# A change to a kernel

A Trainium2 kernel in Tile for eight cores. Each change is traced through the code before it is run; then its result is given, and at the end why.

## The reference

~~~python
import jax, jax.numpy as jnp
from jax import lax
import numpy as np
D_MODEL = 1024
BATCH = 1
SEQ = 1024
DEPTH = 1
DEC_BATCH = 1
DEC_SEQ = 512
PAST_LEN = 128
MIX_WIDTH = D_MODEL
HEAD_DIM = 64
D_FOURIER = MIX_WIDTH // 2
D_LRU = MIX_WIDTH - D_FOURIER
N_FOURIER_HEADS = D_FOURIER // HEAD_DIM
N_LRU_HEADS = D_LRU // HEAD_DIM
D_IN = D_FOURIER + 2 * D_LRU
CONV_WIDTH = 4
CONV_PAD_LEFT = 2
CONV_PAD_RIGHT = CONV_WIDTH - 1 - CONV_PAD_LEFT
LRU_C = 8.0
D_FF = 4 * D_MODEL
N_MOD = 6
EPS = 1e-6
kernel_name = "hybrid_fnet_rglru_adaln_encoder"
def rms_norm(x, g):
    xf = x.astype(jnp.float32)
    y = xf * lax.rsqrt(jnp.mean(xf * xf, axis=-1, keepdims=True) + EPS)
    return (y * g.astype(jnp.float32)).astype(x.dtype)
def fourier_mixer(u, w_f):
    b, s, _ = u.shape
    uh = u.reshape(b, s, N_FOURIER_HEADS, HEAD_DIM).astype(jnp.float32)
    f = jnp.fft.fft2(uh, axes=(1, 3), norm="ortho").real.astype(u.dtype)
    y = jnp.einsum("bshd,hde->bshe", f, w_f)
    return y.reshape(b, s, D_FOURIER)
def centred_depthwise_conv(u, w, bias):
    s = u.shape[1]
    up = jnp.pad(u, ((0, 0), (CONV_PAD_LEFT, CONV_PAD_RIGHT), (0, 0)))
    out = bias
    for k in range(CONV_WIDTH):
        out = out + up[:, k:k + s, :] * w[k]
    return out
def _lru_combine(e1, e2):
    a1, b1 = e1
    a2, b2 = e2
    return a1 * a2, a2 * b1 + b2
def rglru_direction(x, w_r, b_r, w_i, b_i, lam, reverse):
    b, s, _ = x.shape
    xh = x.reshape(b, s, N_LRU_HEADS, HEAD_DIM)
    r = jax.nn.sigmoid(jnp.einsum("bshd,hde->bshe", xh, w_r) + b_r).reshape(b, s, D_LRU)
    i = jax.nn.sigmoid(jnp.einsum("bshd,hde->bshe", xh, w_i) + b_i).reshape(b, s, D_LRU)
    log_a = -LRU_C * r * jax.nn.softplus(-lam)
    a = jnp.exp(log_a)
    mult = jnp.sqrt(jnp.maximum(-jnp.expm1(2.0 * log_a), 0.0))
    bx = mult * (i * x)
    _, h = lax.associative_scan(_lru_combine, (a, bx), axis=1, reverse=reverse)
    return h
def bidirectional_rglru(u, w_rg, b_rg, w_ig, b_ig, lam):
    uf = u.astype(jnp.float32)
    w_rg = w_rg.astype(jnp.float32); b_rg = b_rg.astype(jnp.float32)
    w_ig = w_ig.astype(jnp.float32); b_ig = b_ig.astype(jnp.float32)
    lam = lam.astype(jnp.float32)
    h_fwd = rglru_direction(uf, w_rg[0], b_rg[0], w_ig[0], b_ig[0], lam[0], reverse=False)
    h_bwd = rglru_direction(uf, w_rg[1], b_rg[1], w_ig[1], b_ig[1], lam[1], reverse=True)
    return (h_fwd + h_bwd).astype(u.dtype)
def encoder_layer(x, c, g_mix, g_mlp, w_mod, b_mod, w_in, w_fourier, conv_w, conv_b,
                  w_rgate, b_rgate, w_igate, b_igate, lru_lambda, w_out, w_ff1, w_ff2):
    mod = jax.nn.silu(c.astype(jnp.float32)) @ w_mod.astype(jnp.float32) + b_mod.astype(jnp.float32)
    mod = mod.astype(x.dtype)[:, None, :]
    shift1, scale1, gate1, shift2, scale2, gate2 = jnp.split(mod, N_MOD, axis=-1)
    h = rms_norm(x, g_mix) * (1.0 + scale1) + shift1
    z = h @ w_in
    u_f = z[..., :D_FOURIER]
    u_r = z[..., D_FOURIER:D_FOURIER + D_LRU]
    u_g = z[..., D_FOURIER + D_LRU:]
    y_f = fourier_mixer(u_f, w_fourier)
    u_c = centred_depthwise_conv(u_r, conv_w, conv_b)
    y_r = bidirectional_rglru(u_c, w_rgate, b_rgate, w_igate, b_igate, lru_lambda) * jax.nn.gelu(u_g)
    mix = jnp.concatenate([y_f, y_r], axis=-1) @ w_out
    x = x + gate1 * mix
    h = rms_norm(x, g_mlp) * (1.0 + scale2) + shift2
    ff = jnp.square(jax.nn.relu(h @ w_ff1)) @ w_ff2
    return x + gate2 * ff
def trunk(x, c, g_mix, g_mlp, w_mod, b_mod, w_in, w_fourier, conv_w, conv_b,
          w_rgate, b_rgate, w_igate, b_igate, lru_lambda, w_out, w_ff1, w_ff2, g_final):
    for l in range(DEPTH):
        x = encoder_layer(x, c, g_mix[l], g_mlp[l], w_mod[l], b_mod[l], w_in[l], w_fourier[l],
                          conv_w[l], conv_b[l], w_rgate[l], b_rgate[l], w_igate[l], b_igate[l],
                          lru_lambda[l], w_out[l], w_ff1[l], w_ff2[l])
    return rms_norm(x, g_final)
def setup_float32(seed: int = 0) -> dict:
    key = jax.random.key(0)
    ks = jax.random.split(key, 24)
    f32 = jnp.float32
    nrm = lambda k, shape, scale: (jax.random.normal(k, shape, f32) * scale).astype(f32)
    a0 = jax.random.uniform(ks[18], (DEPTH, 2, D_LRU), f32, 0.9, 0.999)
    return {
        "x_prompt": nrm(ks[0], (BATCH, SEQ, D_MODEL), 1.0),
        "x_sample": nrm(ks[1], (DEC_BATCH, DEC_SEQ, D_MODEL), 1.0),
        "c_prompt": nrm(ks[2], (BATCH, D_MODEL), 1.0),
        "c_sample": nrm(ks[3], (DEC_BATCH, D_MODEL), 1.0),
        "g_mix": 1.0 + nrm(ks[4], (DEPTH, D_MODEL), 0.02),
        "g_mlp": 1.0 + nrm(ks[5], (DEPTH, D_MODEL), 0.02),
        "w_mod": nrm(ks[6], (DEPTH, D_MODEL, N_MOD * D_MODEL), 0.5 * D_MODEL ** -0.5),
        "b_mod": nrm(ks[7], (DEPTH, N_MOD * D_MODEL), 0.02),
        "w_in": nrm(ks[8], (DEPTH, D_MODEL, D_IN), D_MODEL ** -0.5),
        "w_fourier": nrm(ks[9], (DEPTH, N_FOURIER_HEADS, HEAD_DIM, HEAD_DIM), HEAD_DIM ** -0.5),
        "conv_w": nrm(ks[10], (DEPTH, CONV_WIDTH, D_LRU), 0.5),
        "conv_b": nrm(ks[11], (DEPTH, D_LRU), 0.02),
        "w_rgate": nrm(ks[12], (DEPTH, 2, N_LRU_HEADS, HEAD_DIM, HEAD_DIM), HEAD_DIM ** -0.5),
        "b_rgate": nrm(ks[13], (DEPTH, 2, N_LRU_HEADS, HEAD_DIM), 0.02),
        "w_igate": nrm(ks[14], (DEPTH, 2, N_LRU_HEADS, HEAD_DIM, HEAD_DIM), HEAD_DIM ** -0.5),
        "b_igate": nrm(ks[15], (DEPTH, 2, N_LRU_HEADS, HEAD_DIM), 0.02),
        "lru_lambda": jnp.log(a0) - jnp.log1p(-a0),
        "w_out": nrm(ks[16], (DEPTH, MIX_WIDTH, D_MODEL), MIX_WIDTH ** -0.5),
        "w_ff1": nrm(ks[17], (DEPTH, D_MODEL, D_FF), D_MODEL ** -0.5),
        "w_ff2": nrm(ks[19], (DEPTH, D_FF, D_MODEL), D_FF ** -0.5),
        "g_final": 1.0 + nrm(ks[20], (D_MODEL,), 0.02),
    }
def reference_float32(x_prompt, x_sample, c_prompt, c_sample, g_mix, g_mlp, w_mod, b_mod, w_in,
              w_fourier, conv_w, conv_b, w_rgate, b_rgate, w_igate, b_igate, lru_lambda,
              w_out, w_ff1, w_ff2, g_final):
    y_prompt = trunk(x_prompt, c_prompt, g_mix, g_mlp, w_mod, b_mod, w_in, w_fourier, conv_w,
                     conv_b, w_rgate, b_rgate, w_igate, b_igate, lru_lambda, w_out, w_ff1,
                     w_ff2, g_final)
    y_sample = trunk(x_sample, c_sample, g_mix, g_mlp, w_mod, b_mod, w_in, w_fourier, conv_w,
                     conv_b, w_rgate, b_rgate, w_igate, b_igate, lru_lambda, w_out, w_ff1,
                     w_ff2, g_final)
    return (y_prompt, y_sample)
_drawn_inputs = setup_float32
def setup_float32(seed=0):
    import zlib
    import numpy as np
    out = dict(_drawn_inputs(seed))
    spreads = {}
    factors = {'g_mix': 8.0,
     'g_mlp': 18.057,
     'conv_b': 3.863,
     'b_rgate': 23.038,
     'b_igate': 8.0,
     'g_final': 8.049}
    for name, (base, spread) in spreads.items():
        noise = np.random.default_rng([zlib.crc32(name.encode()), seed]).standard_normal(out[name].shape)
        drawn = base * np.exp(spread * noise) if base else spread * noise
        out[name] = __import__('jax').numpy.asarray(drawn.astype(out[name].dtype))
    for name, factor in factors.items():
        out[name] = (out[name] * factor).astype(out[name].dtype)
    return out
def setup_inputs():
    return {k: jnp.asarray(v).astype(jnp.bfloat16) for k, v in setup_float32(0).items()}
def reference(**inputs):
    out = reference_float32(**{k: v.astype(jnp.float32) for k, v in inputs.items()})
    return jax.tree.map(lambda v: v.astype(jnp.bfloat16), out)
~~~

## The kernel

This version passes the check below. Parts that the changes do not touch are left out, as marked.

~~~python
import numpy as np
import ml_dtypes
import concourse.bass as bass
from concourse import mybir
from concourse.masks import make_identity
from concourse.libnrt import PhysicalAddress, get_dma_mask_from_physical, logical_to_physical_core_id
ACT = mybir.ActivationFunctionType
ALU = mybir.AluOpType
BF = mybir.dt.bfloat16
F32 = mybir.dt.float32
EPS = 1e-6
AXES = ("core_a", "core_b", "hbm")
GROUPS = [list(range(8))]
RSQ = ACT.Sqrt
RT2 = float(np.sqrt(2.0))
def input_shard_spec():
    return {
        "w_fourier": (None, AXES, None, None),
        "conv_w": (None, None, AXES),
        "conv_b": (None, AXES),
        "w_rgate": (None, None, AXES, None, None),
        "b_rgate": (None, None, AXES, None),
        "w_igate": (None, None, AXES, None, None),
        "b_igate": (None, None, AXES, None),
        "lru_lambda": (None, None, AXES),
    }
def _tables():
# ... lines 28 to 34 left out
    d = np.arange(64)
    a = 2 * np.pi * ((d[:, None] * d[None, :]) % 64) / 64
    c64 = np.concatenate([np.cos(a), np.cos(a), np.sin(a), np.sin(a)], axis=1) / 8
    b = ml_dtypes.bfloat16
    return c.astype(b), sn.astype(b), c64.astype(b), np.eye(128)[::-1].astype(b)
def kernel(tc, ins, outs):
    nc = tc.nc
    pid = nc.partition_id()
    pid_sp = nc.sync.partition_id()
    V, S, G, T, SY = nc.vector, nc.scalar, nc.gpsimd, nc.tensor, nc.sync
    np_c, np_s, np_c64, np_j = _tables()
    d_c = nc.inline_tensor(np_c, name="dft_c")
    d_s = nc.inline_tensor(np_s, name="dft_s")
    d_c64 = nc.inline_tensor(np_c64, name="dft_c64")
    d_j = nc.inline_tensor(np_j, name="antiid")
    def after(i, j, sync=True):
        cls = mybir.DependencyClass.Sync if sync else mybir.DependencyClass.NoSync
        tc.add_manual_dep(i.ins, j.ins.name, mybir.DependencyInfo(cls, mybir.DependencyReason.DATA), reason="order")
    from contextlib import ExitStack
    with ExitStack() as es:
        cst = es.enter_context(tc.tile_pool(name="cst", bufs=1))
        big = es.enter_context(tc.tile_pool(name="big", bufs=1))
        def at(name, shape, dt, kb):
            return big.tile(list(shape), dt, name=name, tag=name, offset=int(kb * 1024))
        def ct(name, shape, dt):
            return cst.tile(list(shape), dt, name=name)
        wk = es.enter_context(tc.tile_pool(name="wk", bufs=2))
        psp = es.enter_context(tc.tile_pool(name="psp", bufs=1, space=bass.MemoryType.PSUM))
# ... lines 63 to 78 stand in the diff
        for h in range(2):
# ... lines 80 to 91 stand in the diff
        jj_ = ct("jj", [128, 128], BF)
        wgd = ct("wgd", [128, 2, 64], BF)
        epsc = ct("epsc", [128, 1], F32)
        V.memset(epsc[:], EPS)
        warm = ct("warm", [128, 1], F32)
# ... lines 97 to 107 stand in the diff
        V.memset(wri[:], 0.0)
        GE = ct("GE", [128, 3, 128], BF)
        V.memset(GE[:], 0.0)
        U = [at("U0", [128, 1028], BF, 129), at("U1", [128, 516], BF, 131.0625)]
        for c in range(2):
            L = (1024, 512)[c]
            V.memset(U[c][:, 0:2], 0.0)
            V.memset(U[c][:, L + 1:L + 4], 0.0)
        yA = [at("yAP", [128, 8, 128], BF, 145), at("yAS", [128, 8, 64], BF, 144)]
        mall1 = at("mall1", [16, 256], F32, 190.5)
        mall2 = at("mall2", [16, 512], F32, 191.5)
        rall = ct("rall", [128, 8, 2], F32)
# ... lines 120 to 125 stand in the diff
        V.tensor_scalar(cs[:], cT[:], 0.5, None, op0=ALU.mult)
        sil = ct("sil", [128, 2, 8], BF)
        V.scalar_tensor_tensor(out=sil[:], in0=sc[:], scalar=1.0, in1=cs[:], op0=ALU.add, op1=ALU.mult)
        lab = ct("lab", [128, 4], F32)
# ... lines 130 to 155 stand in the diff
        inc_r = cc.remote_dma_broadcast_einops(rall[:], ssx[:], remote_sem=cc.sems[0], repeat="R p f -> S p R f")
        trig_r = cc.last_trigger
        cc.wait_inc(cc.sems[2], inc_m1, acquire=[mall1[:]])
        cc.wait_inc(cc.sems[0], inc_r, acquire=[rall[:]])
# ... lines 160 to 179 stand in the diff
        dft = [at("dftc", [128, 4, 513], BF, 113), at("dfts", [128, 4, 513], BF, 117.125)]
        for k in range(2):
            wload(dft[0][:, 2 * k:2 * k + 2].rearrange("p a b -> p (a b)"), d_c[:, k * 1026:(k + 1) * 1026])
            wload(dft[1][:, 2 * k:2 * k + 2].rearrange("p a b -> p (a b)"), d_s[:, k * 1026:(k + 1) * 1026])
        wmod2 = at("wmod2", [128, 8, 512], BF, 181.5)
        for h in range(4):
            wload(wmod2[:, 2 * h:2 * h + 2, :], wm[:, 2 * h:2 * h + 2, bass.ds(pid * 512 + 2048, 512)])
        wout = at("wout", [128, 8, 1024], BF, 64)
        for h in range(2):
# ... lines 189 to 209 stand in the diff
        modT1 = ct("modT1", [128, 16, 2], F32)
        V.tensor_copy(modT1[:].rearrange("p (r j) c -> p j r c", j=2), p_m[:, 0:32].rearrange("p (j r c) -> p j r c", j=2, c=2))
        A1 = ct("A1", [128, 8, 2], F32)
# ... lines 213 to 225 stand in the diff
        zt = at("zt", [128, 12, 192], BF, 121.25)
        fe = at("fe", [128, 4, 128], BF, 125.75)
        fo = at("fo", [128, 4, 64], BF, 126.75)
        ug = at("ug", [128, 1536], BF, 132.125)
        uc = at("uc", [128, 3, 512], BF, 135.125)
        hh = at("hh", [128, 3, 512], BF, 138.125)
        y = [at("yP", [128, 8, 128], BF, 141.125), at("yS", [128, 8, 64], BF, 189.5)]
        def z_pair(b):
            p = ps("z")
            for k in range(2):
                j = 2 * b + k
                c = j // 8
                for t in range(8):
                    lt = xP[:, j, t, :] if c == 0 else xS[:, j - 8, t, :]
                    T.matmul(p[:, k * 192:(k + 1) * 192], lhsT=lt, rhs=wsc[:, c, t, :], start=(t == 0), stop=(t == 7))
            for k in range(2):
                j = 2 * b + k
                r = rall[:, j, 0:1] if j < 8 else rsS[:, j - 8:j - 7]
                if k:
                    S.activation(zt[:, j, :], p[:, k * 192:(k + 1) * 192], ACT.Copy, scale=r)
                else:
                    V.tensor_scalar(zt[:, j, :], p[:, k * 192:(k + 1) * 192], r, None, op0=ALU.mult)
        tmpo = {2: (44, 46, 47, 49, 51, 53), 0: (80, 82, 83, 85, 87, 89), 1: (91, 93, 94, 96, 98, 100)}
        P = {}
        def ch_mm(q):
            c = q // 2
            p_u, p_g = ps("g"), ps("g")
            for k in range(4):
                j = 4 * q + k
                jr = (7 - j) if c == 0 else (19 - j)
                T.matmul(p_u[0:64, k * 128:(k + 1) * 128], lhsT=zt[:, j, 64:128], rhs=ident[:], start=True, stop=True)
                T.matmul(p_u[64:128, k * 128:(k + 1) * 128], lhsT=zt[:, jr, 64:128], rhs=jj_[:], start=True, stop=True)
            for k in range(4):
                j = 4 * q + k
                T.matmul(p_g[64:128, k * 128:(k + 1) * 128], lhsT=zt[:, j, 128:192], rhs=ident[:], start=True, stop=True)
            P["u", q], P["ug", q] = p_u, p_g
        def ch_u(q):
            c = q // 2
            o = 512 * (q % 2)
            p_u = P["u", q]
            S.activation(U[c][0:64, 2 + o:2 + o + 512], p_u[0:64, :], ACT.Identity, bias=bcol[0:64, c:c + 1])
            V.tensor_scalar(U[c][64:128, 1 + o:1 + o + 512], p_u[64:128, :], bcol[64:128, c:c + 1], None, op0=ALU.add)
        def ch_g(q):
            c = q // 2
            S.activation(ug[64:128, q * 512:(q + 1) * 512], P["ug", q][64:128, :], ACT.Identity, bias=bcol[64:128, 4 + c:5 + c])
            gt = at(f"gt{q}", [128, 512], F32, {2: 40, 0: 42, 1: 60}[q])[64:128]
            u = ug[64:128, q * 512:(q + 1) * 512]
            G.tensor_mul(gt, u, u)
            G.tensor_scalar(gt, gt, 0.044715, 1.0, op0=ALU.mult, op1=ALU.add)
            G.tensor_mul(gt, gt, u)
            P["g", q] = gt
        def conv(q):
            c = q // 2
            o = 512 * (q % 2)
            p_c = ps("g")
            for k in range(4):
                T.matmul(p_c[:], lhsT=dg[:, k, :], rhs=U[c][:, o + k:o + k + 512], start=(k == 0), stop=(k == 3))
            V.tensor_scalar(uc[:, q, :], p_c[:], svc[:, 4:5], None, op0=ALU.add)
        def gate_mm(q):
            for g in range(2):
# ... lines 286 to 293 stand in the diff
            a2 = at(f"a2{q}", [128, 512], F32, b[3])
            tl = at(f"tl{q}", [128, 512], F32, b[4])
            gx = at(f"gx{q}", [128, 512], F32, b[5])
# ... lines 297 to 310 stand in the diff
        def sqrt_(q):
            a2 = P[q][0]
            S.activation(a2[:], a2[:], ACT.Sqrt)
        def gelu_act(q):
            gt = P["g", q]
            S.activation(gt, gt, ACT.Tanh, scale=0.7978845608028654)
        def gelu_mul(q):
            u = ug[64:128, q * 512:(q + 1) * 512]
            V.scalar_tensor_tensor(out=u, in0=P["g", q], scalar=1.0, in1=u, op0=ALU.add, op1=ALU.mult)
        def lru_out(q):
            c = q // 2
            rq = (1, 0, 2)[q]
            p_h = ps("g")
            T.matmul(p_h[64:128, :], lhsT=identh[:, 0:64], rhs=hh[:, q, :], start=True, stop=False)
            T.matmul(p_h[64:128, :], lhsT=identh[:, 64:128], rhs=hh[:, rq, :][:, ::-1], start=False, stop=True)
            f = CN[c]
            ov = y[0][64:128, 4 * q:4 * q + 4, :] if c == 0 else y[1][64:128, :, :]
# ... lines 328 to 335 stand in the diff
        p_zb = ps("h")
        for t in range(8):
# ... lines 338 to 345 stand in the diff
        bcol = ct("bcol", [128, 6], F32)
        V.tensor_copy(bcol[:, 0:4], p_bc[:, 0:4])
# ... lines 348 to 395 stand in the diff
            for j in range(4):
# ... lines 397 to 414 stand in the diff
        T.matmul(p_gm[:, 128:192], lhsT=c64[:, 128:256], rhs=wf[:], start=True, stop=True)
        GO = ct("GO", [128, 2, 64], BF)
        for k, (o, sg) in enumerate(((0, 1.0), (128, -1.0), (128, 1.0))):
            V.tensor_scalar(GE[0:64, k, 0:64], p_gm[0:64, o:o + 64], sg, None, op0=ALU.mult)
            V.tensor_scalar(GE[64:128, k, 64:128], p_gm[64:128, o:o + 64], sg * RT2, None, op0=ALU.mult)
# ... lines 420 to 432 stand in the diff
        T.matmul(p_r[:, 0:256], lhsT=GE[:, 0, :], rhs=Eb[:, 1:257][:, ::-1], start=True, stop=False)
        T.matmul(p_r[:, 0:256], lhsT=GE[:, 2, :], rhs=Ob[:, 1:257][:, ::-1], start=False, stop=True)
        V.tensor_copy(y[1][0:64, 0:4, :], p_f[64:128, 0:256].rearrange("p (s f) -> p s f", f=64))
        V.tensor_copy(y[1][0:64, 4:8, :], p_r[64:128, 0:256].rearrange("p (s f) -> p s f", f=64))
        def a2a_send(c):
# ... lines 438 to 468 stand in the diff
            p = ps("h", (128, 8, n), BF)
            for t in range(8):
                T.transpose(p[:, t, :], xin[c][:, t * 128:(t + 1) * 128], ident[0:n, 0:n])
            S.activation(xo[:, :, CS[c]], p[:], ACT.Copy)
        w1 = []
        w1s = ins["w_ff1"][0].rearrange("(t p) n -> p t n", p=128)
        for q in range(16):
            w1.append(at(f"w1_{q}", [128, 8, 256], BF, 4 * q))
            for h in range(2):
                wload(w1[q][:, 4 * h:4 * h + 4], w1s[:, 4 * h:4 * h + 4, q * 256:(q + 1) * 256])
        p_g = ps("h", (128, 128), BF)
        T.transpose(p_g[:, 0:24], gsrc[:], ident[0:24, 0:24])
        V.tensor_copy(gall[:, 8:24], p_g[:, 8:24])
        modT2 = ct("modT2", [128, 32, 2], F32)
        A2 = ct("A2", [128, 8, 2], F32)
        def mod2_cols():
            p_m2 = ps("g")
            for j in range(4):
                T.transpose(p_m2[:, j * 16:(j + 1) * 16], mall2[:, j * 128:(j + 1) * 128], identf[:])
            V.tensor_copy(modT2[:].rearrange("p (r j) c -> p j r c", j=4), p_m2[:, 0:64].rearrange("p (j r c) -> p j r c", j=4, c=2))
            for c in range(2):
                V.scalar_tensor_tensor(out=A2[:, :, c], in0=modT2[:, 16:24, c], scalar=1.0, in1=gall[:, 8:16], op0=ALU.add, op1=ALU.mult)
        CO = [slice(64, 192), slice(0, 64)]
        x1 = at("x1", [128, 8, 192], F32, 150)
        ff = at("ff", [128, 32, 192], BF, 156)
        h2 = at("h2", [128, 8, 192], BF, 168)
        sq = at("sq", [128, 8, 192], BF, 171)
        xg = at("xg", [128, 8, 192], BF, 174)
        r2 = [ct("r2P", [128, 128], F32), ct("r2S", [128, 64], F32)]
        def mix_out(c, mid=None):
            n = CN[c]
            per = 4
            p_s = ps("h", (128, n))
            p_x = [ps("g", (128, per, n)) for _ in range(2)]
            for m in range(8):
                for r in range(8):
                    T.matmul(p_x[m // per][:, m % per, :], lhsT=wout[:, r, m * 128:(m + 1) * 128], rhs=yA[c][:, r, :], start=(r == 0), stop=(r == 7))
            if mid:
                mid()
            for b in range(2):
                ms = range(b * per, (b + 1) * per)
                for m in ms:
                    V.scalar_tensor_tensor(out=x1[:, m, CO[c]], in0=p_x[b][:, m % per, :], scalar=modT2[:, m, c:c + 1], in1=xo[:, m, CS[c]],
                                           op0=ALU.mult, op1=ALU.add)
                S.activation(sq[:, b * per:(b + 1) * per, CO[c]], x1[:, b * per:(b + 1) * per, CO[c]], ACT.Square)
            def rest():
                for m in range(8):
                    T.matmul(p_s[:], lhsT=onesm[:], rhs=sq[:, m, CO[c]], start=(m == 0), stop=(m == 7))
                S.activation(r2[c][:], p_s[:], RSQ, bias=epsc[:])
                V.reciprocal(r2[c][:], r2[c][:])
                for m in range(8):
                    t_ = wk.tile([128, n], F32, name="xr", tag=f"xr{c}")
                    V.scalar_tensor_tensor(out=t_[:], in0=x1[:, m, CO[c]], scalar=A2[:, m, c:c + 1], in1=r2[c][:], op0=ALU.mult, op1=ALU.mult)
                    S.activation(h2[:, m, CO[c]], t_[:], ACT.Identity, bias=modT2[:, 8 + m, c:c + 1])
            return rest
        def ff1(c, lo, hi):
            n = CN[c]
            per = 512 // n
            for b in range(lo, hi):
                p_f = ps("z", (128, per, n))
                for k in range(per):
                    f = b * per + k
                    for t in range(8):
                        T.matmul(p_f[:, k, :], lhsT=w1[f // 2][:, t, (f % 2) * 128:(f % 2) * 128 + 128], rhs=h2[:, t, CO[c]],
                                 start=(t == 0), stop=(t == 7))
                rl = wk.tile([128, per, n], BF, name="rl", tag="rl")
                S.activation(rl[:], p_f[:], ACT.Relu)
                V.tensor_mul(ff[:, b * per:(b + 1) * per, CO[c]], rl[:], rl[:])
        lru_out(0)
        lru_out(1)
# ... lines 539 to 547 left out
        w2s = ins["w_ff2"][0].rearrange("(f p) n -> p f n", p=128)
# ... lines 549 to 556 left out
        c2 = es.enter_context(tc.collective(replica_groups=GROUPS, shared_outs=[a[:] for a in ya], sems=2))
# ... lines 558 to 562 left out
        def ff2(g, q):
            n, lo = GN[g], GL[g]
            sl = slice(lo, lo + n)
            if q == 0:
                pq[g] = ps("z")
                po[g] = ps("h", (n, 1024), BF)
            for k in range(2):
                m = 2 * q + k
                p_x = ps("g", (128, n))
                for f in range(32):
                    T.matmul(p_x[:], lhsT=wf2[q][:, f, k * 128:(k + 1) * 128], rhs=ff[:, f, sl], start=(f == 0), stop=(f == 31))
                for h in range(n // 64):
                    c = 1 if g == 0 and h == 0 else 0
                    V.scalar_tensor_tensor(out=x1[:, m, lo + 64 * h:lo + 64 * h + 64], in0=p_x[:, 64 * h:64 * h + 64],
                                           scalar=modT2[:, 24 + m, c:c + 1], in1=x1[:, m, lo + 64 * h:lo + 64 * h + 64],
                                           op0=ALU.mult, op1=ALU.add)
                S.activation(sq[:, m, sl], x1[:, m, sl], ACT.Square)
                V.tensor_scalar(xg[:, m, sl], x1[:, m, sl], gall[:, 16 + m:17 + m], None, op0=ALU.mult)
                flush()
                def tail(m=m, g=g, sl=sl, n=n):
                    T.transpose(po[g][:, m * 128:(m + 1) * 128], xg[:, m, sl], ident[:])
                    T.matmul(pq[g][0:n, 0:1], lhsT=sq[:, m, sl], rhs=onesm[:, 0:1], start=(m == 0), stop=(m == 7))
                pend.append(tail)
        rf = ct("rf", [128, 2], F32)
        yo = [at("yo0", [128, 1024], BF, 177), at("yo1", [64, 1024], BF, 179)]
        def fin(g):
            flush()
            n = GN[g]
            S.activation(rf[0:n, g:g + 1], pq[g][0:n, 0:1], RSQ, bias=epsc[0:n, :])
            V.reciprocal(rf[0:n, g:g + 1], rf[0:n, g:g + 1])
            V.tensor_scalar(yo[g][:, 0:512], po[g][:, 0:512], rf[0:n, g:g + 1], None, op0=ALU.mult)
            S.activation(yo[g][:, 512:1024], po[g][:, 512:1024], ACT.Copy, scale=rf[0:n, g:g + 1])
        def send(g):
            for arm in tc.SwitchCoreId([mybir.EngineType.Pool], n=256):
                first = arm.logical - arm.logical % 8
                node = arm.node_id_4 & 1
                def hop(r):
                    src = logical_to_physical_core_id(first + r, node, trn_type="TRN2")
                    dst = logical_to_physical_core_id(first, node, trn_type="TRN2")
                    return src, dst, get_dma_mask_from_physical(src, dst)
                rank = arm.logical % 8
                src, dst, mask = hop(rank)
                assert src == arm.pa.phys and src // 8 == dst // 8
                pa = PhysicalAddress.from_phys(dst)
                c2.remote_dma_fused([bass.RemoteDMATransfer(
                    dma_engine_mask=mask, srcs=[yo[g][:]],
                    dsts=[bass.Dst(ya[g][:, rank, :], rid=pa.rid, pnc=pa.pnc, write_sem=c2.sems[g].sem)])])
                if rank == 0:
                    c2.wait_inc(c2.sems[g], sum(bin(hop(r)[2]).count("1") for r in range(8)), acquire=[ya[g][:]])
            op = outs[0][0].rearrange("(r h p) f -> h p r f", p=64, h=2)
            os_ = outs[1][0].rearrange("(r p) f -> p r f", p=64)
            for r in tc.Switch({mybir.EngineType.SP: pid_sp}, 8):
                if r == 0:
                    if g == 0:
                        SY.dma_start(out=os_, in_=ya[0][0:64])
                        SY.dma_start(out=op[0], in_=ya[0][64:128])
                    else:
                        SY.dma_start(out=op[1], in_=ya[1][:])
# ... lines 621 to 625 left out
~~~

## The check

Each version is built for the chip and then run in the instruction-level simulator with its race detector on. The run must end, and the outputs must be finite and agree with the reference within bounds. A version can fail by a data race, a semaphore race, a deadlock, NaN or inf, wrong values, a read of memory that it has not written, or a refusal by the build. The simulator fills memory that was never written with NaN and refuses most reads of bytes that still belong to an earlier tile. Tile gives a tile its slot at its first write; tiles of one tag take their slots in the order in which the code first writes them, while other ready work may be reordered; a deadlock over slots is found when the kernel is built. The race detector takes semaphore waits and drains, with what follows from them, as order. Queue order serves between TensorE's matmuls and transposes, except in the row-tile case below; on another engine it does not order a compute instruction's write after an earlier compute instruction's read, whatever the distance. It also counts as data races, when nothing orders them, two engines on one PSUM bank and 32-partition quadrant, reads included; two matmuls from different row tiles of one tiling mode into one bank and quadrant; and two Pool instructions in which different Q7 cores both read or both write the same 16 partitions, the cores being counted from each operand's start partition. A wait on an engine's compute instruction covers its earlier compute instructions. Most reads of SBUF or PSUM bytes last written under another tensor's name are refused, padding included.

## Change 1, to the kernel above

~~~diff
--- before.py
+++ after.py
@@ -63,16 +63,21 @@
         NB = {"z": 2, "g": 4, "h": 2}
         def ps(tag="g", shape=(128, 512), dt=F32):
             return psp.tile(list(shape), dt, name="ps_" + tag, tag=tag, bufs=NB[tag])
-        ms = es.enter_context(tc.manual_schedule(engines={mybir.EngineType.PE, mybir.EngineType.DVE, mybir.EngineType.Activation}))
+        ms = es.enter_context(tc.manual_schedule(engines={mybir.EngineType.PE, mybir.EngineType.DVE, mybir.EngineType.Activation,
+                                                  mybir.EngineType.Pool}))
         CN = [128, 64]
         CS = [slice(0, 128), slice(128, 192)]
         cT = ct("cT", [128, 2, 8], BF)
         S.dma_start(out=cT[:, 0, :], in_=ins["c_prompt"][0].rearrange("(p t) -> p t", t=8))
         S.dma_start(out=cT[:, 1, :], in_=ins["c_sample"][0].rearrange("(p t) -> p t", t=8))
+        gsrc = ct("gsrc", [24, 128], BF)
+        S.dma_start(out=gsrc[0:8, :], in_=ins["g_mix"][0].rearrange("(t p) -> t p", p=128))
         lam = ct("lam", [128, 1], BF)
         S.dma_start(out=lam[:], in_=ins["lru_lambda"].rearrange("o a d -> (o a d)"))
-        gsrc = ct("gsrc", [24, 128], BF)
-        S.dma_start(out=gsrc[0:8, :], in_=ins["g_mix"][0].rearrange("(t p) -> t p", p=128))
+        xr = [at("xrP", [128, 8, 1024], BF, 8), at("xrS", [128, 4, 1024], BF, 0)]
+        def xs_load(j):
+            return SY.dma_start(out=xr[1][:, j], in_=ins["x_sample"][0, 128 * j:128 * j + 128])
+        xs_load(0)
         bmod = ct("bmod", [1, 768], BF)
         wmod1 = at("wmod1", [128, 8, 256], BF, 32)
         wm = ins["w_mod"][0].rearrange("(p t) n -> p t n", t=8)
@@ -80,12 +85,12 @@
             SY.dma_start(out=wmod1[:, 4 * h:4 * h + 4], in_=wm[:, 4 * h:4 * h + 4, bass.ds(pid * 256, 256)])
         SY.dma_start(out=bmod[:, 0:256], in_=ins["b_mod"][:, bass.ds(pid * 256, 256)])
         xin = [at("xin0", [128, 1024], BF, 24), at("xin1", [64, 1024], BF, 26)]
+        win = at("win", [128, 8, 192], BF, 104)
+        for b in range(3):
+            SY.dma_start(out=win[:, :, b * 64:(b + 1) * 64],
+                         in_=ins["w_in"][0, :, bass.ds(pid * 64 + b * 512, 64)].rearrange("(t p) c -> p t c", p=128))
         SY.dma_start(out=xin[1][:], in_=ins["x_sample"][0, bass.ds(pid * 64, 64)])
         SY.dma_start(out=xin[0][:], in_=ins["x_prompt"][0, bass.ds(pid * 128, 128)])
-        xr = [at("xrP", [128, 8, 1024], BF, 8), at("xrS", [128, 4, 1024], BF, 0)]
-        for j in range(4):
-            SY.dma_start(out=xr[1][:, j], in_=ins["x_sample"][0, 128 * j:128 * j + 128])
-        win = at("win", [128, 8, 192], BF, 104)
         sv = ct("sv", [8, 128], BF)
         c64 = ct("c64", [64, 256], BF)
         wf = ct("wf", [64, 64], BF)
@@ -97,11 +102,14 @@
         S.activation(warm[:], epsc[:], ACT.Tanh)
         ident = ct("ident", [128, 128], BF)
         make_identity(nc, ident[:])
+        G.memset(sv[:], 0.0)
+        identh = ct("identh", [128, 128], BF)
         identf = ct("identf", [16, 16], F32)
         make_identity(nc, identf[:])
+        dummy = at("dummy", [128, 512], BF, 40)
+        V.memset(dummy[:], 0.0)
         oneb = ct("oneb", [1, 2], BF)
         V.memset(oneb[:], 1.0)
-        V.memset(sv[:], 0.0)
         onesm = ct("onesm", [128, 128], BF)
         V.memset(onesm[:], 1.0 / 1024)
         wri = ct("wri", [128, 2, 128], BF)
@@ -120,6 +128,13 @@
         cc_cm = tc.collective(replica_groups=GROUPS, sems=5,
                               shared_outs=[yA[0][:], yA[1][:], mall1[:], mall2[:], rall[:]])
         cc = cc_cm.__enter__()
+        G.dma_start(out=sv[0:4, 0:64], in_=ins["conv_w"][0])
+        G.dma_start(out=sv[4:5, 0:64], in_=ins["conv_b"][:, :])
+        G.dma_start(out=sv[5:6, :], in_=ins["b_rgate"][:, :, 0, :].rearrange("o a d -> o (a d)"))
+        G.dma_start(out=sv[6:7, :], in_=ins["b_igate"][:, :, 0, :].rearrange("o a d -> o (a d)"))
+        G.dma_start(out=wgd[:, 0, :], in_=ins["w_rgate"][0, :, 0].rearrange("a d e -> (a d) e"))
+        G.dma_start(out=wgd[:, 1, :], in_=ins["w_igate"][0, :, 0].rearrange("a d e -> (a d) e"))
+        G.tensor_scalar(identh[:], ident[:], 0.25, None, op0=ALU.mult)
         sc = ct("sc", [128, 2, 8], F32)
         S.activation(sc[:], cT[:], ACT.Tanh, scale=0.5)
         cs = ct("cs", [128, 2, 8], F32)
@@ -130,26 +145,38 @@
         S.activation(lab[:, 0:1], lam[:], ACT.Abs)
         S.activation(lab[:, 1:2], lab[:, 0:1], ACT.Exp, scale=-1.0)
         S.activation(lab[:, 2:3], lab[:, 1:2], ACT.Ln, bias=1.0)
+        S.activation(warm[:], lab[:, 2:3], RSQ)
         V.tensor_scalar(lab[:, 3:4], lam[:], -1.0, 0.0, op0=ALU.mult, op1=ALU.max)
         ssx = ct("ssx", [128, 2], F32)
         V.memset(ssx[:], 1.0)
         dump = [at("dump0", [128, 1024], BF, 48), at("dump1", [64, 1024], BF, 50)]
+        xP = at("xP", [128, 8, 8, 128], BF, 80)
+        xS = at("xS", [128, 4, 8, 128], BF, 96)
+        def tr(c, j):
+            p = ps("g", (128, 8, 128), BF)
+            for t in range(8):
+                T.transpose(p[:, t, :], xr[c][:, j, t * 128:(t + 1) * 128], ident[:])
+            dst = (xP, xS)[c]
+            V.tensor_copy(dst[:, j, 0:5], p[:, 0:5])
+            S.activation(dst[:, j, 5:8], p[:, 5:8], ACT.Copy)
+        for _ in range(4):
+            T.matmul(ps("h")[:], lhsT=ident[:], rhs=dummy[:], start=True, stop=True)
         pm = ps("z", (2, 512))
         for t in range(8):
             T.matmul(pm[:, 0:256], lhsT=sil[:, :, t], rhs=wmod1[:, t, :], start=(t == 0), stop=False)
         T.matmul(pm[:, 0:256], lhsT=oneb[:], rhs=bmod[:, 0:256], start=False, stop=True)
-        V.scalar_tensor_tensor(out=dump[1][:], in0=xin[1][:], scalar=1.0, in1=xin[1][:], op0=ALU.mult, op1=ALU.mult,
-                               accum_out=ssx[0:64, 1:2])
-        S.activation(dump[0][:], xin[0][:], ACT.Square, accum_out=ssx[:, 0:1])
         modrow1 = ct("modrow1", [2, 256], F32)
         V.tensor_copy(modrow1[:], pm[:, 0:256])
         inc_m1 = cc.remote_dma_broadcast_einops(mall1[:], modrow1[:], remote_sem=cc.sems[2], repeat="R c n -> S (R c) n")
         trig_m = cc.last_trigger
-        i = None
-        for b in range(3):
-            i = SY.dma_start(out=win[:, :, b * 64:(b + 1) * 64],
-                             in_=ins["w_in"][0, :, bass.ds(pid * 64 + b * 512, 64)].rearrange("(t p) c -> p t c", p=128))
-            after(i, trig_m)
+        tr(1, 0)
+        gall = ct("gall", [128, 24], F32)
+        p_g1 = ps("h", (128, 128), BF)
+        T.transpose(p_g1[:, 0:8], gsrc[0:8, :], ident[0:8, 0:8])
+        V.tensor_copy(gall[:, 0:8], p_g1[:, 0:8])
+        V.scalar_tensor_tensor(out=dump[1][:], in0=xin[1][:], scalar=1.0, in1=xin[1][:], op0=ALU.mult, op1=ALU.mult,
+                               accum_out=ssx[0:64, 1:2])
+        S.activation(dump[0][:], xin[0][:], ACT.Square, accum_out=ssx[:, 0:1])
         S.activation(ssx[:], ssx[:], RSQ, scale=1.0 / 1024, bias=epsc[:])
         V.reciprocal(ssx[:], ssx[:])
         V.tensor_copy(ssx[64:128, 1:2], ssx[0:64, 1:2])
@@ -160,20 +187,20 @@
         loads = []
         def wload(out, in_):
             i = SY.dma_start(out=out, in_=in_)
-            after(i, trig_r if len(loads) < 4 else loads[-4])
+            if len(loads) < 6:
+                after(i, trig_m)
+            elif len(loads) < 9:
+                after(i, trig_r)
+            else:
+                after(i, loads[-4])
             loads.append(i)
+        for j in range(1, 4):
+            loads.append(xs_load(j))
+        SY.dma_start(out=jj_[:], in_=d_j[:, :])
         for j in range(8):
             wload(xr[0][:, j], ins["x_prompt"][0, 128 * j:128 * j + 128])
-            if j == 3:
-                SY.dma_start(out=jj_[:], in_=d_j[:, :])
-                SY.dma_start(out=sv[0:4, 0:64], in_=ins["conv_w"][0])
-                SY.dma_start(out=sv[4:5, 0:64], in_=ins["conv_b"][:, :])
-                SY.dma_start(out=sv[5:6, :], in_=ins["b_rgate"][:, :, 0, :].rearrange("o a d -> o (a d)"))
-                SY.dma_start(out=sv[6:7, :], in_=ins["b_igate"][:, :, 0, :].rearrange("o a d -> o (a d)"))
-                SY.dma_start(out=wgd[:, 0, :], in_=ins["w_rgate"][0, :, 0].rearrange("a d e -> (a d) e"))
-                SY.dma_start(out=wgd[:, 1, :], in_=ins["w_igate"][0, :, 0].rearrange("a d e -> (a d) e"))
-                SY.dma_start(out=c64[:], in_=d_c64[:, :])
-                SY.dma_start(out=wf[:], in_=ins["w_fourier"][0, 0])
+        SY.dma_start(out=c64[:], in_=d_c64[:, :])
+        SY.dma_start(out=wf[:], in_=ins["w_fourier"][0, 0])
         SY.dma_start(out=gsrc[8:16, :], in_=ins["g_mlp"][0].rearrange("(t p) -> t p", p=128))
         SY.dma_start(out=gsrc[16:24, :], in_=ins["g_final"].rearrange("(t p) -> t p", p=128))
         SY.dma_start(out=bmod[:, 256:768], in_=ins["b_mod"][:, bass.ds(pid * 512 + 2048, 512)])
@@ -189,21 +216,12 @@
             for r in range(4):
                 wload(wout[64 * h:64 * h + 64, 2 * r:2 * r + 2],
                       ins["w_out"][0, 512 * h + 128 * r:512 * h + 128 * r + 128, :].rearrange("(r p) n -> p r n", p=64))
-        xP = at("xP", [128, 8, 8, 128], BF, 80)
-        xS = at("xS", [128, 4, 8, 128], BF, 96)
-        def tr(c, j):
-            p = ps("g", (128, 8, 128), BF)
-            for t in range(8):
-                T.transpose(p[:, t, :], xr[c][:, j, t * 128:(t + 1) * 128], ident[:])
-            dst = (xP, xS)[c]
-            V.tensor_copy(dst[:, j, 0:4], p[:, 0:4])
-            S.activation(dst[:, j, 4:8], p[:, 4:8], ACT.Copy)
-        for j in range(4):
+        for j in range(1, 4):
             tr(1, j)
-        gall = ct("gall", [128, 24], F32)
-        p_g1 = ps("h", (128, 128), BF)
-        T.transpose(p_g1[:, 0:8], gsrc[0:8, :], ident[0:8, 0:8])
-        V.tensor_copy(gall[:, 0:8], p_g1[:, 0:8])
+        p_sv = ps("h", (128, 128), BF)
+        T.transpose(p_sv[:, 0:8], sv[:], ident[0:8, 0:8])
+        svc = ct("svc", [128, 8], F32)
+        V.tensor_copy(svc[:], p_sv[:, 0:8])
         p_m = ps("h")
         for j in range(2):
             T.transpose(p_m[:, j * 16:(j + 1) * 16], mall1[:, j * 128:(j + 1) * 128], identf[:])
@@ -213,13 +231,27 @@
         for c in (1, 0):
             V.scalar_tensor_tensor(out=A1[:, :, c], in0=modT1[:, 8:16, c], scalar=1.0, in1=gall[:, 0:8], op0=ALU.add, op1=ALU.mult)
         wsc = at("wsc", [128, 2, 8, 192], BF, 107)
-        def scale_win(c):
-            for t in range(8):
-                if t % 2:
-                    S.activation(wsc[:, c, t, :], win[:, t, :], ACT.Copy, scale=A1[:, t, c:c + 1])
-                else:
-                    V.tensor_scalar(wsc[:, c, t, :], win[:, t, :], A1[:, t, c:c + 1], None, op0=ALU.mult)
-        scale_win(1)
+        for t in range(8):
+            if t in (2, 5, 7):
+                S.activation(wsc[:, 1, t, :], win[:, t, :], ACT.Copy, scale=A1[:, t, 1:2])
+            else:
+                V.tensor_scalar(wsc[:, 1, t, :], win[:, t, :], A1[:, t, 1:2], None, op0=ALU.mult)
+        for t in range(8):
+            G.tensor_scalar(wsc[:, 0, t, :], win[:, t, :], A1[:, t, 0:1], None, op0=ALU.mult)
+        dk = ct("dk", [128, 4], F32)
+        G.tensor_copy(dk[0:64, :], svc[0:64, 0:4])
+        G.tensor_copy(dk[64:128, :], svc[64:128, 0:4][:, ::-1])
+        dg = ct("dg", [128, 4, 128], BF)
+        for k in range(4):
+            G.tensor_scalar(dg[:, k, :], ident[:], dk[:, k:k + 1], None, op0=ALU.mult)
+        G.tensor_copy(wri[0:64, :, 0:64], wgd[0:64])
+        G.tensor_copy(wri[64:128, :, 64:128], wgd[64:128])
+        hb = ct("hb", [128, 2], F32)
+        V.tensor_scalar(hb[:], svc[:, 5:7], 0.5, None, op0=ALU.mult)
+        hs = ct("hs", [128, 3], F32)
+        V.tensor_add(lab[:, 3:4], lab[:, 3:4], lab[:, 2:3])
+        for k, f in enumerate((-4.0, 4.0)):
+            V.tensor_scalar(hs[:, k:k + 1], lab[:, 3:4], f, None, op0=ALU.mult)
         rsS = ct("rsS", [128, 4], F32)
         V.tensor_copy(rsS[0:64, :], rall[0:64, 0:8:2, 1])
         V.tensor_copy(rsS[64:128, :], rall[64:128, 1:8:2, 1])
@@ -286,8 +318,15 @@
                 p_t = ps("g")
                 T.matmul(p_t[:], lhsT=wri[:, g, :], rhs=uc[:, q, :], start=True, stop=True)
                 P["t", q, g] = p_t
-        def gate_act(q):
+        def gate_act(q, part=None):
             b = tmpo[q]
+            if part is None or part == 0:
+                gate_act1(q, b)
+            if part is None or part == 1:
+                gate_act2(q)
+            if part is None or part == 2:
+                gate_act3(q)
+        def gate_act1(q, b):
             thr = at(f"thr{q}", [128, 512], F32, b[0])
             thi = at(f"thi{q}", [128, 512], BF, b[1])
             aa = at(f"aa{q}", [128, 512], F32, b[2])
@@ -297,14 +336,18 @@
             for g, th in enumerate((thr, thi)):
                 S.activation(th[:], P["t", q, g][:], ACT.Tanh, scale=0.5, bias=hb[:, g:g + 1])
             S.activation(aa[:], thr[:], ACT.Exp, scale=hs[:, 0:1], bias=hs[:, 0:1])
+            P[q] = (a2, gx, aa, tl, thr, thi)
+        def gate_act2(q):
+            a2, gx, aa, tl, thr, thi = P[q]
             S.activation(tl[:], thr[:], ACT.Tanh, scale=hs[:, 1:2], bias=hs[:, 1:2])
             V.scalar_tensor_tensor(out=gx[:], in0=thi[:], scalar=1.0, in1=uc[:, q, :], op0=ALU.add, op1=ALU.mult)
             V.tensor_mul(a2[:], aa[:], aa[:])
+        def gate_act3(q):
+            a2, gx, aa, tl, thr, thi = P[q]
             V.scalar_tensor_tensor(out=a2[:], in0=a2[:], scalar=1.0, in1=tl[:], op0=ALU.add, op1=ALU.mult)
             V.tensor_scalar(a2[:], a2[:], 0.0, None, op0=ALU.max)
-            P[q] = (a2, gx, aa)
         def lru_scan(q):
-            a2, gx, aa = P[q]
+            a2, gx, aa = P[q][:3]
             V.tensor_mul(gx[:], gx[:], a2[:])
             init = hh[:, 0, 511:512] if q == 1 else 0.0
             V.tensor_tensor_scan(hh[:, q, :], aa[:], gx[:], init, op0=ALU.mult, op1=ALU.add)
@@ -328,8 +371,6 @@
             V.tensor_mul(ov, p_h[64:128, :].rearrange("p (s f) -> p s f", f=f),
                          ug[64:128, q * 512:(q + 1) * 512].rearrange("p (s f) -> p s f", f=f))
         z_pair(4)
-        tr(0, 0)
-        tr(0, 1)
         z_pair(5)
         sh1 = ct("sh1", [128, 8, 2], BF)
         V.tensor_copy(sh1[:], modT1[:, 0:8, :])
@@ -338,8 +379,7 @@
             T.matmul(p_zb[0:2, 0:192], lhsT=sh1[:, t, :], rhs=win[:, t, :], start=(t == 0), stop=(t == 7))
         zb = ct("zb", [2, 192], F32)
         V.tensor_copy(zb[:], p_zb[0:2, 0:192])
-        scale_win(0)
-        tr(0, 2)
+        tr(0, 0)
         p_bc = ps("h")
         for k, (o, lo) in enumerate(((64, 0), (64, 64), (0, 0), (0, 64), (128, 64))):
             T.matmul(p_bc[lo:lo + 64, 2 * (k // 2):2 * (k // 2) + 2], lhsT=zb[:, o:o + 64], rhs=identf[0:2, 0:2], start=True, stop=True)
@@ -348,48 +388,36 @@
         V.tensor_copy(bcol[64:128, 4:6], p_bc[64:128, 4:6])
         ch_mm(2)
         ch_u(2)
-        tr(0, 3)
+        tr(0, 1)
         ch_g(2)
         z_pair(0)
-        V.tensor_copy(sv[0:5, 64:128], sv[0:5, 0:64])
-        p_sv = ps("h", (128, 128), BF)
-        T.transpose(p_sv[:, 0:8], sv[:], ident[0:8, 0:8])
-        svc = ct("svc", [128, 8], F32)
-        V.tensor_copy(svc[:], p_sv[:, 0:8])
-        dk = ct("dk", [128, 4], F32)
-        V.tensor_copy(dk[0:64, :], svc[0:64, 0:4])
-        V.tensor_copy(dk[64:128, :], svc[64:128, 0:4][:, ::-1])
-        dg = ct("dg", [128, 4, 128], BF)
-        for k in range(4):
-            V.tensor_scalar(dg[:, k, :], ident[:], dk[:, k:k + 1], None, op0=ALU.mult)
-        hb = ct("hb", [128, 2], F32)
-        V.tensor_scalar(hb[:], svc[:, 5:7], 0.5, None, op0=ALU.mult)
-        hs = ct("hs", [128, 3], F32)
-        V.tensor_add(lab[:, 3:4], lab[:, 3:4], lab[:, 2:3])
-        for k, f in enumerate((-4.0, 4.0)):
-            V.tensor_scalar(hs[:, k:k + 1], lab[:, 3:4], f, None, op0=ALU.mult)
-        V.tensor_copy(wri[0:64, :, 0:64], wgd[0:64])
-        V.tensor_copy(wri[64:128, :, 64:128], wgd[64:128])
-        identh = ct("identh", [128, 128], BF)
-        V.tensor_scalar(identh[:], ident[:], 0.25, None, op0=ALU.mult)
+        tr(0, 2)
+        conv(2)
+        tr(0, 3)
         tr(0, 4)
-        conv(2)
+        gate_mm(2)
+        z_pair(1)
+        gate_act(2, 0)
         tr(0, 5)
-        z_pair(1)
-        gate_mm(2)
+        gate_act(2, 1)
+        z_pair(2)
         tr(0, 6)
-        gate_act(2)
         tr(0, 7)
-        z_pair(2)
+        gate_act(2, 2)
+        z_pair(3)
+        G.tensor_copy(fe[:, :, 64:128], zt[:, 8:12, 0:64])
         gelu_act(2)
-        gelu_mul(2)
-        z_pair(3)
+        sqrt_(2)
         uf = zt[:, :, 0:64]
-        G.tensor_copy(fe[:, :, 64:128], uf[:, 8:12])
-        sqrt_(2)
         V.tensor_add(fe[:, :, 0:64], uf[:, 0:4], uf[:, 4:8])
         V.tensor_sub(fo[:], uf[:, 0:4], uf[:, 4:8])
+        pm2 = ps("z", (2, 512))
+        for t in range(8):
+            T.matmul(pm2[:], lhsT=sil[:, :, t], rhs=wmod2[:, t, :], start=(t == 0), stop=False)
+        T.matmul(pm2[:], lhsT=oneb[:], rhs=bmod[:, 256:768], start=False, stop=True)
         ch_mm(0)
+        gelu_mul(2)
+        lru_scan(2)
         ch_u(0)
         p_e, p_d = ps("h"), ps("h")
         for k, p in enumerate((p_e, p_d)):
@@ -397,18 +425,20 @@
                 T.matmul(p[:, 0:257], lhsT=fe[:, j, :], rhs=dft[k][:, j, 0:257], start=(j == 0), stop=(j == 3))
         ch_mm(1)
         ch_u(1)
-        lru_scan(2)
-        ch_g(0)
-        ch_g(1)
         Eb = at("Eb", [128, 257], BF, 127.25)
         Ob = at("Ob", [128, 257], BF, 127.8125)
         EOb = at("EOb", [128, 256], BF, 128.375)
         S.activation(Eb[:], p_e[:, 0:257], ACT.Copy)
         S.activation(Ob[:], p_d[:, 0:257], ACT.Copy)
-        conv(0)
-        conv(1)
         V.scalar_tensor_tensor(out=Eb[0:64, 0:1], in0=bcol[0:64, 2:3], scalar=32.0, in1=p_e[0:64, 0:1], op0=ALU.mult, op1=ALU.add)
         V.scalar_tensor_tensor(out=Eb[64:128, 0:1], in0=bcol[64:128, 3:4], scalar=16.0, in1=p_e[64:128, 0:1], op0=ALU.mult, op1=ALU.add)
+        modrow2 = at("modrow2", [2, 512], F32, 57)
+        S.activation(modrow2[:], pm2[:], ACT.Copy)
+        inc_m2 = cc.remote_dma_broadcast_einops(mall2[:], modrow2[:], remote_sem=cc.sems[3], repeat="R c n -> S (R c) n")
+        cc.wait_inc(cc.sems[3], inc_m2, acquire=[mall2[:]])
+        ch_g(0)
+        ch_g(1)
+        conv(0)
         p_gm = ps("z")
         T.matmul(p_gm[:, 0:64], lhsT=c64[:, 0:128], rhs=wf[:], start=True, stop=True)
         T.matmul(p_gm[:, 64:128], lhsT=c64[:, 64:192], rhs=wf[:], start=True, stop=True)
@@ -420,13 +450,9 @@
         for k, sg in enumerate((-1.0, 1.0)):
             V.tensor_copy(GO[0:64, k, :], p_gm[0:64, 64:128])
             V.tensor_scalar(GO[64:128, k, :], p_gm[64:128, 64:128], sg, None, op0=ALU.mult)
+        lru_out(2)
+        conv(1)
         gate_mm(0)
-        gate_act(0)
-        p_o = ps("h")
-        for k in range(2):
-            for j in range(4):
-                T.matmul(p_o[64 * k:64 * k + 64, 0:256], lhsT=fo[:, j, :], rhs=dft[k][:, j, 257:513], start=(j == 0), stop=(j == 3))
-        lru_out(2)
         p_f, p_r = ps("z"), ps("h")
         T.matmul(p_f[:, 0:256], lhsT=GE[:, 0, :], rhs=Eb[:, 0:256], start=True, stop=False)
         T.matmul(p_f[:, 0:256], lhsT=GE[:, 1, :], rhs=Ob[:, 0:256], start=False, stop=True)
@@ -438,31 +464,28 @@
             inc = cc.remote_dma_broadcast_einops(yA[c][:], y[c][:], remote_sem=cc.sems[(1, 4)[c]], rearrange="R p S f -> S p R f")
             cc.wait_inc(cc.sems[(1, 4)[c]], inc, acquire=[yA[c][:]])
         a2a_send(1)
-        S.activation(EOb[:], p_o[:, 0:256], ACT.Copy)
+        gate_act(0)
+        p_o = ps("h")
+        for k in range(2):
+            for j in range(4):
+                T.matmul(p_o[64 * k:64 * k + 64, 0:256], lhsT=fo[:, j, :], rhs=dft[k][:, j, 257:513], start=(j == 0), stop=(j == 3))
         gate_mm(1)
         gate_act(1)
         gelu_act(0)
         gelu_act(1)
+        S.activation(EOb[:], p_o[:, 0:256], ACT.Copy)
+        S.activation(y[0][0:64, 0:4, 0:128:2], p_f[0:64, 0:256].rearrange("p (s f) -> p s f", f=64), ACT.Copy)
+        S.activation(y[0][0:64, 4:8, 0:128:2], p_r[0:64, 0:256].rearrange("p (s f) -> p s f", f=64), ACT.Copy)
         gelu_mul(0)
         gelu_mul(1)
-        S.activation(y[0][0:64, 0:4, 0:128:2], p_f[0:64, 0:256].rearrange("p (s f) -> p s f", f=64), ACT.Copy)
-        S.activation(y[0][0:64, 4:8, 0:128:2], p_r[0:64, 0:256].rearrange("p (s f) -> p s f", f=64), ACT.Copy)
         p_n = ps("h")
         T.matmul(p_n[0:64, 0:256], lhsT=GO[:, 0, :], rhs=EOb[:], start=True, stop=True)
         T.matmul(p_n[0:64, 256:512], lhsT=GO[:, 1, :], rhs=EOb[:, ::-1], start=True, stop=True)
         sqrt_(0)
         sqrt_(1)
+        S.activation(y[0][0:64, :, 1:128:2], p_n[0:64, :].rearrange("p (s f) -> p s f", f=64), ACT.Copy)
         lru_scan(0)
         lru_scan(1)
-        pm2 = ps("z", (2, 512))
-        for t in range(8):
-            T.matmul(pm2[:], lhsT=sil[:, :, t], rhs=wmod2[:, t, :], start=(t == 0), stop=False)
-        T.matmul(pm2[:], lhsT=oneb[:], rhs=bmod[:, 256:768], start=False, stop=True)
-        modrow2 = at("modrow2", [2, 512], F32, 48)
-        S.activation(modrow2[:], pm2[:], ACT.Copy)
-        inc_m2 = cc.remote_dma_broadcast_einops(mall2[:], modrow2[:], remote_sem=cc.sems[3], repeat="R c n -> S (R c) n")
-        cc.wait_inc(cc.sems[3], inc_m2, acquire=[mall2[:]])
-        S.activation(y[0][0:64, :, 1:128:2], p_n[0:64, :].rearrange("p (s f) -> p s f", f=64), ACT.Copy)
         xo = at("xo", [128, 8, 192], BF, 147)
         for c in (1, 0):
             n = CN[c]
~~~

### Trace

**Step 1. The hunks, in order.**
- `manual_schedule` gains `EngineType.Pool`. `gsrc` is loaded before `lam`. `xr`, `xs_load` and `xs_load(0)` come early.
- The `win` tile (104 KiB) and its three loads move ahead of the `xin` loads.
- `sv` is zeroed by Pool. `identh` is declared, and `dummy` is placed at 40 KiB.
- Six small loads (`sv`, `wgd`) go onto the Pool queue, and `identh` is computed on Pool.
- A warm `RSQ` is added. `xP`, `xS` and `tr` move up with a 5/3 split. Four dummy matmuls use tag "h". `tr(1,0)` and `p_g1` move up.
- The `wload` ordering changes. `p_sv`/`svc` move up.
- `wsc[:,0]`, `dk`, `dg` and `wri` go to Pool; `hb` and `hs` move up.
- `gate_act` is split in three.
- The z/tr/conv order changes. The block around the old `p_sv` is removed.
- `pm2`, `modrow2` (now at 57 KiB) and the `mall2` exchange move up. `lru_out(2)`, `p_o` and the `y` copies move.

**Step 2. Early loads and offsets.** `xrS` covers 0–8 KiB, `xrP` 8–24, `xin` 24–28, `wmod1` 32–36 and `dummy` 40–41. `gt2` takes 40–42 later under its own name, written first by `G.tensor_mul(gt, u, u)`. `win` takes 104–107 and `wsc` 107–113 (2·8·192·2 = 6144 bytes). `modrow2` takes 57–59; `gx2` ends at 55 and `gt1` starts at 60. `w1_14` (56–60) comes later, after the exchange is traced. The `dump` tiles (48–52) precede `aa2`, `a2` and `tl` of q=2, which are written first under new names. No stale-name read appears.

**Step 3. `wload` order.** `loads` holds three `xs_load` entries when the loop starts. Trips with lengths 3, 4 and 5 wait on `trig_m`, lengths 6 to 8 on `trig_r`, and later ones on `loads[-4]`, always an earlier SP DMA. Could a trigger need one of these loads? `trig_m` needs `modrow1`, hence `wmod1`, `bmod` and `cT`; `trig_r` needs `ssx`, hence `xin`. All those loads are issued earlier, so no cycle forms.

**Step 4. Tag "h" (2 slots).** The dummies have no reader, so each slot can be released after its matmul. Then come `p_g1`, `p_sv`, `p_m`, `p_zb`, `p_bc`, `p_e`, `p_d`, `p_r`, `p_o`, `p_n`. `p_r` needs `p_e` finished: `Eb` and the two `scalar_tensor_tensor` lines precede it. `p_o` needs `p_d`, read by the `Ob` copy. `p_n` needs `p_r` or `p_o` finished: the `EOb` copy, the `y[1]` copy and the `y[0][0:64, 4:8...]` activation all stand before `p_n`. The order closes.

**Step 5. Tags "z" and "g".** "z" runs `pm`, six z pairs, `pm2`, `p_gm`, `p_f`. `p_f` needs `pm2` read, and `S.activation(modrow2[:], pm2[:], ...)` is earlier. On "g", `ch_mm(0)` and `ch_mm(1)` fill four slots. `conv(0)` then reuses `p_u` of q=0, read by `ch_u(0)`. `lru_out(2)` reuses the slot of `p_u` of q=1, read in `ch_u(1)`, or of `p_g` of q=0, read in `ch_g(0)`. The two `gate_mm(0)` tiles reuse the slots of `conv(0)` and `lru_out(2)`, whose DVE reads are written earlier. `gate_mm(1)` reuses the slots of `conv(1)` and one `gate_mm(0)` tile, read by `gate_act(0)`. No later instruction is needed to free a slot.

**Step 6. Transposes before z.** `z_pair(0)` needs `xP[:,0]` and `xP[:,1]`: `tr(0,0)` and `tr(0,1)` precede it. `z_pair(1)` follows `tr(0,2)` and `tr(0,3)`; `z_pair(3)` follows `tr(0,6)` and `tr(0,7)`. Within `tr`, the 0:5 and 5:8 reads share a bank across DVE and ScalarE. The Trainium skill's PSUM page makes that a collision if simultaneous, but Tile tracks bank overlap between engines and serializes the pair.

**Step 7. Pool's new work.** No new Pool operand is in PSUM: `win`, `A1`, `svc`, `dk`, `ident` and `wgd` are SBUF tiles. `dk[64:128]` starts at partition 64, so its first core is not the one that handles those partitions in the 128-partition `dg` operation. The Trainium skill's GPSIMD page says such a read-after-write needs a semaphore wait; Tile records the `dk` dependency and generates the wait. The two `dk` copies touch disjoint halves, as do the `wri` copies. The Pool order of `wsc`, `dk`, `dg`, `wri`, `ch_g(2)`, `fe`, the `mall2` trigger, then `ch_g(0)` has no operand produced behind its consumer.

**Step 8. The columns of `sv`.** Who writes `sv[0:5, 64:128]`? The writers now are `G.memset(sv[:], 0.0)`, `sv[0:4, 0:64]` from `conv_w`, `sv[4:5, 0:64]` from `conv_b`, and rows 5 and 6 at full width. The removed block contained `V.tensor_copy(sv[0:5, 64:128], sv[0:5, 0:64])`, and the moved `p_sv` block begins at the transpose. No printed line replaces the copy or loads the second half. The 64-channel shard makes a 128-wide row require that duplicate. Those columns are therefore zero, initialized rather than unwritten.

**Step 9. Following the zeros.** `T.transpose(p_sv[:, 0:8], sv[:], ...)` maps columns 64–127 to partitions 64–127, so `svc[64:128, 0:5]` is 0. `dk[64:128, :]` is 0, so `dg[64:128, k, :]` is 0 for k = 0 through 3. In `conv(q)` the four matmuls give 0 on partitions 64–127, and the bias `svc[64:128, 4:5]` adds 0. `uc[64:128, q, :]` is 0 for q = 0, 1 and 2.

Those partitions hold the time-reversed direction, as `zt[:, jr, 64:128]` with `jj_` shows. `gx = (thi+1)*uc` is 0. The scan starts from 0.0 or from a zero carried state, so `hh[64:128]` is 0. `lru_out` adds `identh[:, 64:128]` applied to `hh[:, rq, :][:, ::-1]`, which now contributes nothing. `h_bwd` vanishes for both outputs and on every core.

**Step 10. Could it become NaN?** With `uc` 0, the tanh gates depend only on `hb` and stay finite; `a2` is clamped at 0 before `Sqrt`. The new `RSQ` warm call takes ln(1+exp(-|λ|)), which is positive. The result is finite.

**Step 11. Remaining places.** `gate_act3` and `lru_scan` unpack `P[q]`, set in `gate_act1`. `hs` columns 0 and 1 are written before use. The `mall2` exchange has its own `cc.sems[3]`, used once. Lines after the final `send` are left out and do not decide this.

**Step 12. Forecast.** Nothing traced in slots, waits or placement stops the run first. The lost duplicate of the convolution taps and bias is certain on every schedule and removes the whole backward recurrence, half of the LRU sum before `w_out`. That is too large for a tolerance. The expected outcome is finite but wrong outputs.

Verdict before the run: it gives wrong values (chance of passing: 3 in 100).

### Result

The version gave wrong values.

~~~text
AssertionError: relative error 7.796360e-01 > 2e-2
assert 0.7796359746467536 < 0.02
~~~

## Trying a fix

Steps 8 and 9 found this: the relative error 0.7796 against the bound 0.02 fits zeros in sv[0:5, 64:128], which erase the backward recurrence. The taps and bias must be duplicated before T.transpose reads sv, so the lost copy belongs directly ahead of p_sv.

~~~diff
--- before.py
+++ after.py
@@ -219,4 +219,5 @@
         for j in range(1, 4):
             tr(1, j)
+        V.tensor_copy(sv[0:5, 64:128], sv[0:5, 0:64])
         p_sv = ps("h", (128, 128), BF)
         T.transpose(p_sv[:, 0:8], sv[:], ident[0:8, 0:8])
~~~

The copy gives svc[64:128, 0:5] the taps and bias again, so dk, dg and uc carry the reversed direction. It needs only the Pool memset and two Pool-queue loads, all issued before it and before `trig_m` and `trig_r`, so no cycle forms. It adds no tile and no bytes. The remaining risk is a wrong value elsewhere that the large error hid, which the traced rows, offsets and slots do not suggest. Chance of passing: 93 in 100.

The patched version passed the check.

The pass confirms that the missing duplicate was the only fault that the check saw; the patched version was not run on a chip. The patch cures the fault and keeps the whole change, with `svc` still built early. It gives up nothing but one more DVE copy ahead of the transpose. Two loads on the Pool queue into `sv[0:4, 64:128]` and `sv[4:5, 64:128]` would serve as well, though no run tried them.

## Why change 1 failed

The deciding rule comes from the code: both halves of a tap or bias row of `sv` must be filled before the transpose, if the column it makes is to serve 128 partitions as it stands. Before the change, `V.tensor_copy(sv[0:5, 64:128], sv[0:5, 0:64])` stood just ahead of that transpose and did this. The memset only made the gap finite. A chip would compute the same zeros, by the code's arithmetic; not run there.

The trace in hindsight. Step 8 decided it, by asking who writes the second half of rows 0 to 4, and step 9 carried the zeros through to the lost `h_bwd`.

One step has false words. Step 5 says the two `gate_mm(0)` tiles "reuse the slots of `conv(0)` and `lru_out(2)`". The two `gate_mm(0)` tiles likely take the slots of `P["ug", 1]`, read in `ch_g(1)`, and of `conv(0)`. `gate_mm(1)` then likely takes those of `lru_out(2)` and `conv(1)`, not "one `gate_mm(0)` tile". Every reader still comes earlier, so the conclusion stands.

The patched version differs from the failing one by one line. Its pass settles the doubts over slots, load order and Pool operands for the simulator.

To carry over. When a block of code is moved or split, list each statement of the old block and check that one of the new writers fills every column the moved transpose reads; a memset can hide a lost copy as finite zeros.
